# A change to a kernel

A Trainium2 kernel in raw Bass. Each change is traced through the code before it is run; then its result is given, and at the end why.

## The inputs

From the reference program:

~~~python
D_MODEL = 1024
BATCH = 1
SEQ = 256
DEPTH = 2
N_MIXERS = 2
N_MLSTM = (DEPTH + 1) // 2
N_HGRN = DEPTH // 2
CHUNK = 64
M_HEADS = 8
M_DV = D_MODEL // M_HEADS
M_DQK = M_DV // 2
M_QK = M_HEADS * M_DQK
M_V = M_HEADS * M_DV
M_PROJ = 2 * M_QK + 2 * M_V + 2 * M_HEADS
CONV_K = 4
IGATE_CAP = 15.0
HG_EXPAND = 128
HG_HEADS = D_MODEL // HG_EXPAND
HG_DK = HG_EXPAND
HG_DV = D_MODEL // HG_HEADS
HG_PROJ = 2 * HG_HEADS * HG_DK + 2 * D_MODEL
D_FF = 2816
N_EXPERTS = 8
TOP_K = 2
D_FF_EXPERT = D_FF // 2
EPS = 1e-6
NEG = -1e30
F_FLOOR = 1e-30
DEPTH_2 = 1
MEM_LEN = 256
MOBA_HEADS = 8
MOBA_HEAD_DIM = 64
MOBA_BLOCK = 256
MOBA_TOPK = 3
FOX_HEADS = 8
FOX_HEAD_DIM = 64
MEM_HEADS = 4
MEM_HEAD_DIM = 128
Q_BLOCK = 128
ROPE_THETA = 500000.0
ROPE_FRACTION_DIV = 4
N_BRANCHES = 3
D_FF_2 = ((-((-8 * D_MODEL) // 3)) + 255) // 256 * 256
NORM_EPS = 1e-6
MOBA_WIDTH = MOBA_HEADS * MOBA_HEAD_DIM
FOX_WIDTH = FOX_HEADS * FOX_HEAD_DIM
MEM_WIDTH = MEM_HEADS * MEM_HEAD_DIM
def setup_inputs(seed=0):
    out = dict(first_inputs(seed))
    for name, value in second_inputs(seed + 1).items():
        if name != "x":
            out[name + "_2"] = value
    return out
def setup_inputs(seed=0):
    import zlib
    import numpy as np
    out = dict(_drawn_inputs(seed))
    spreads = {}
    factors = {'norm1_w': 3.685,
     'norm2_w': 2.859,
     'm_i_bias': 8.0,
     'm_conv_b': 8.0,
     'm_norm_w': 6.537,
     'h_norm_w': 4.588,
     'g_q_moba_2': 4.199,
     'g_k_moba_2': 5.651,
     'g_q_fox_2': 4.697,
     'g_k_fox_2': 4.615,
     'g_q_mem_2': 8.0,
     'g_k_mem_2': 8.0,
     'g_mem_2': 5.847,
     'b_forget_2': 32.272}
    for name, (base, spread) in spreads.items():
        noise = np.random.default_rng([zlib.crc32(name.encode()), seed]).standard_normal(out[name].shape)
        drawn = base * np.exp(spread * noise) if base else spread * noise
        out[name] = jnp.asarray(drawn.astype(out[name].dtype))
    for name, factor in factors.items():
        out[name] = (out[name] * factor).astype(out[name].dtype)
    return out
~~~

## The kernel

This version passes the check below. Parts that the changes do not touch are left out, as marked.

~~~python
from contextlib import ExitStack
import numpy as np
import concourse.bass as bass
from concourse import mybir
SEQ, D = 256, 1024
KT = D // 128
TT = SEQ // 128
M_HEADS, M_DQK, M_DV = 8, 64, 128
M_QK, M_V = M_HEADS * M_DQK, M_HEADS * M_DV
H_HEADS, H_D = 8, 128
D_FF, N_EXPERTS = 2816, 8
D_GROUP = D_FF // 2
# ... lines 13 to 18 left out
N_RAW, N_HL = 3, 3
N_RAW_E = 6
UNIT = 2048
LEVELS = 7
V_NORM1, V_NORM2, V_C, V_CONVW, V_CONVB, V_MNORM, V_LB, V_HNORM, V_GMIX, V_GMEM, V_GFFN = \
    0, 16, 32, 40, 72, 80, 88, 96, 104, 112, 120
C_ID, C_CAUSAL, C_CAUSALT, C_COS, C_SIN, C_FOX, C_RANK, C_LEVEL = 0, 128, 256, 384, 400, 416, 434, 448
C_COLS = C_LEVEL + (LEVELS + 1) * 128
BRANCHES = ((0, A_HEADS, A_D, True, False), (A_HEADS, A_HEADS, A_D, True, True),
            (2 * A_HEADS, C_HEADS, C_D, False, False))
NORMED = ((0, 0, A_D, 0, 0, 0), (1, A_D, A_D, 0, 1, 1), (None, 4 * A_D + C_D, C_D, 2, 1, 2),
# ... lines 30 to 37 stand in the diff
E_TP = ((3, 6, 6), (14, 18, 18))
E_DOWN = ((7, 9), (19, 21))
E_BACK = ((8, 10), (20, 23))
# ... lines 41 to 52 left out
ATT_UNITS = (gate_units(0) + gate_units(1) + gate_units(2)
             + branch_units(0) + branch_units(1) + branch_units(2))
N_PAIRS = N_HEADS // 2
ATT_UNITS_IN = ((0, 1),) + tuple((u,) for u in range(2, 12))
ATT_INSIDE = 12
assert len(ATT_UNITS_IN) == N_PAIRS + 1 and len(ATT_UNITS) == ATT_INSIDE + 6
# ... lines 59 to 73 stand in the diff
    return 4 + h % 2
def t_bank_s(gh):
    return 2 * (gh % 2)
# ... lines 77 to 80 left out
          (9, 1): ((1, 2),), (10, 0): ((1, 3), (0, "o")), (10, 1): ((1, 4),), (11, 0): ((1, 5),), (11, 1): ((1, 6),),
          (12, 0): ((1, 7),), (12, 1): ((1, 8),), (13, 1): ((1, "o"),), (14, 1): ((0, "t"),), (16, 1): ((1, "t"),),
          (17, 1): ((1, "c"), (1, "g"))}
# ... lines 84 to 89 stand in the diff
    return 2 * ((PAIR_LEVELS + j % 2) % 4)
def h_step_bank(n):
    return 2 * ((PAIR_LEVELS + 2 + n % 2) % 4)
def shape_constants():
# ... lines 94 to 99 left out
    half = rot // 2
# ... lines 101 to 117 left out
def build(nc, t, out):
# ... lines 119 to 121 left out
    with ctx:
        ctx.enter_context(nc.allow_non_contiguous_dma(reason="small parameters"))
        def sb(name, shape, dt=fp):
            return ctx.enter_context(nc.sbuf_tensor(name, shape, dt))
        def sem(name):
            return ctx.enter_context(nc.semaphore(name))
# ... lines 128 to 131 left out
        AH = sb("AH", [128, KT, SEQ], fr)
        AL = sb("AL", [128, KT, SEQ], fr)
        HH = sb("HH", [128, 12, SEQ], fr)
        HL = sb("HL", [128, 12, SEQ], fr)
        acc = sb("acc", [128, 3, UNIT])
        GB = sb("GB", [128, 2, D])
        cst = sb("cst", [128, C_COLS])
        ones = sb("ones", [128, SEQ])
        identb = sb("identb", [128, 128], bf)
        maskb = sb("maskb", [128, 2, 128], bf)
        vec = sb("vec", [128, 128])
        adab = sb("adab", [128, 96])
        mod = sb("mod", [128, 4, KT])
        cond = sb("cond", [128, KT])
# ... lines 146 to 149 left out
        with ExitStack() as plain:
            AF = plain.enter_context(nc.sbuf_tensor("AF", [128, KT, SEQ], fp))
            TS = plain.enter_context(nc.sbuf_tensor("TS", [128, TT, D], fp))
            Z = plain.enter_context(nc.sbuf_tensor("Z", [128, 10240], fp))
# ... lines 154 to 158 left out
        ps = ctx.enter_context(nc.psum_tensor("ps", [128, 8, 512], fp))
# ... lines 160 to 178 left out
        raw_full = [sem(f"raw_full{i}") for i in range(N_RAW_E)]
        w_hi, w_lo = sem("w_hi"), sem("w_lo")
        w_used = sem("w_used")
        ada_used = sem("ada_used")
        ada_sum, gate_in, late_gate = sem("ada_sum"), sem("gate_in"), sem("late_gate")
        ps_free = sem("ps_free")
# ... lines 185 to 190 left out
        x_ready, x_part, tile_used, f_high = sem("x_ready"), sem("x_part"), sem("tile_used"), sem("f_high")
        sq_done = sem("sq_done")
        ts_ready, tp_done, a_ready = sem("ts_ready"), sem("tp_done"), sem("a_ready")
# ... lines 194 to 203 left out
        half_set, hn_half, mod_set = sem("half_set"), sem("hn_half"), sem("mod_set")
# ... lines 205 to 221 left out
        qk = Z[:, 0:2048].rearrange("p (k t) -> p k t", k=KT)
        vx = Z[:, 2048:2048 + TT * M_HEADS * 129].rearrange("p (i h e) -> p i h e", i=TT, h=M_HEADS)
        og = tok(Z[:, 4352:6400])
# ... lines 225 to 230 stand in the diff
        flatA = AF[:, :, :].rearrange("p k t -> p (k t)")
        flatT = TS[:, :, :].rearrange("p i n -> p (i n)")
        hq, hk, hb = acc[:, 0, :], acc[:, 1, :], acc[:, 2, :]
# ... lines 234 to 249 left out
        raw_at = [raw[:, i, :] for i in range(N_RAW)] + [acc[:, 0, :], acc[:, 2, :], Z[:, 2048:4096]]
# ... lines 251 to 262 left out
        ada_w = [t["ada_w"][l].rearrange("(k p) n -> k p n", p=128) for l in range(2)]
        m_in, m_out = wview(t["m_w_in"][0]), wview(t["m_w_out"][0])
# ... lines 265 to 271 left out
        class Walk:
# ... lines 273 to 278 left out
            def next_raw(self):
                s = self.slot
                self.slot = (s + 1) % self.depth
                self.uses[s] = self.uses[s] + 1
                return s, self.uses[s] * 16
# ... lines 284 to 287 left out
            def next_pair(self):
                p, b = self.pair, self.pb
                self.pair, self.pb = p + 1, (b + 1) % 4
                return p, 2 * b
# ... lines 292 to 302 left out
        E_COLS = [(512 * c, min(512, D_GROUP - 512 * c)) for c in range(3)]
        E_JOBS = [4 * E_COLS[j // 4][1] for j in range(12)] + JOBS[12:]
        LEAD = 2
        def at_least(eng, s, v):
            if not isinstance(v, int) or v > 0:
                eng.wait_ge(s, v)
        block = ctx.enter_context(nc.Block())
        @block.sync
        def _(sp):
            w = Walk()
            def load(w, src, n, view):
                slot, _ = w.next_raw()
                if slot in w.free_at:
                    s, v = w.free_at[slot]
                    sp.wait_ge(s, v)
                sp.dma_start(view(raw_at[slot][:, 0:n]), src).then_inc(raw_full[slot], 16)
                return slot
# ... lines 320 to 323 left out
            def m_unit(w, wm, k0, nk, c0, n=512):
                slot = load(w, wm[:, k0:k0 + nk, c0:c0 + n], nk * n, lambda r: r.rearrange("p (k n) -> p k n", k=nk))
                u, _ = w.next_unit()
                w.free_at[slot] = (w_lo, u + 1)
            def ada_unit(w, layer, chunk, k):
# ... lines 329 to 334 stand in the diff
                        m_unit(w, wm, k0, 4, c0 + 512 * c)
            def group(w, wg, wu, wd, side=lambda j: None):
                for c, (c0, n) in enumerate(COLS):
                    t_unit(w, wg, c0, n)
                    side(2 * c)
                    t_unit(w, wu, c0, n)
                    side(2 * c + 1)
                for c in range(2):
                    for n, (k0, nk) in enumerate(KS):
                        m_unit(w, wd, k0, nk, 512 * c)
                        side(12 + 3 * c + n)
            def expert(w, e, j0, j1, later=0):
# ... lines 347 to 349 left out
                units = [(wm, k0, 4, c0, n) for c0, n in E_COLS for wm in (wg, wu) for k0 in (0, 4)]
# ... lines 351 to 353 left out
            def half(w, names, e, side=lambda j: None):
                g, u, d = (t[n][0] for n in names)
                cut = slice(e * D_GROUP, (e + 1) * D_GROUP) if isinstance(e, int) else bass.ds(e * D_GROUP, D_GROUP)
                group(w, wview(g[:, cut]), wview(u[:, cut]), wview(d[cut, :]), side)
            for k in range(KT):
# ... lines 359 to 377 stand in the diff
            for u, unit in enumerate(units):
                unit()
                if u in H_ADA:
                    ada_unit(w, 1, 2, H_ADA.index(u))
# ... lines 382 to 396 left out
            sp.wait_ge(*w.free_at[N_RAW])
# ... lines 398 to 413 left out
            for i in range(TT):
                sp.wait_ge(out_ready, i + 2)
                sp.dma_start(out_rows[:, i, 512:D], X[:, i, 512:D]).then_inc(out_done, 16)
# ... lines 417 to 425 left out
        def _(act):
            steps = [0]
            def link(ins):
                steps[0] += 1
                ins.then_inc(act_step, 1)
                act.wait_ge(act_step, steps[0])
            act.dma_start(cst[:, C_ID:C_ID + 128], t["shape_consts"][:, C_ID:C_ID + 128]).then_inc(cst_in, 16)
# ... lines 433 to 443 left out
            act.activation(cond[:, :], vec[:, V_C:V_C + 8], ACT.Silu).then_inc(cond_set, 1)
            act.dma_start(cst[:, C_ID + 128:], t["shape_consts"][:, C_ID + 128:]).then_inc(cst_in, 16)
            def hi(w, n=UNIT):
                s, full = w.next_raw()
                u, h = w.next_unit()
                act.wait_ge(raw_full[s], full)
                at_least(act, w_used, u - N_HL + 1)
                act.activation(whi[:, h, 0:n], raw_at[s][:, 0:n], ACT.Copy).then_inc(w_hi, 1)
# ... lines 452 to 454 left out
            def skip_raw(w, n):
                for _ in range(n):
                    w.next_raw()
            roots = [0]
            def root(n, c0=0):
                roots[0] += 1
                act.wait_ge(root_in, roots[0])
                act.activation(rs[:, c0:c0 + n], rs[:, c0:c0 + n], ACT.Sqrt).then_inc(root_out, 1)
            halves_set = [0]
            def second_half(scale, shift=None, split=True):
# ... lines 465 to 468 left out
                for k in range(4):
                    src = ps[:, bank + k // 2, SEQ * (k % 2):SEQ * (k % 2) + SEQ]
                    if shift is None:
                        ins = act.activation(AF[:, 4 + k, :], src, ACT.Identity, scale=scale[:, 4 + k:5 + k])
                    else:
                        ins = act.activation(AF[:, 4 + k, :], src, ACT.Identity, bias=shift[:, 4 + k:5 + k],
                                             scale=scale[:, 4 + k:5 + k])
                if split:
# ... lines 477 to 486 stand in the diff
                        kk = 4 * q + k
                        act.activation(AH[:, kk, :], ps[:, bank + k // 2, SEQ * (k % 2):SEQ * (k % 2) + SEQ], ACT.Identity,
                                       scale=scale if isinstance(scale, float) else scale[:, kk:kk + 1]).then_inc(f_high, 1)
            def squares(src):
# ... lines 491 to 494 left out
            def first_squares(n):
                act.wait_ge(x_part, 3 * n + 1)
# ... lines 497 to 499 left out
            def second_squares(n):
                for i in range(TT):
                    act.wait_ge(x_part, 3 * n + 2 + i)
# ... lines 503 to 505 left out
            def group(w, side=lambda j: None, begin=0):
                first_unit, first_pb, done = w.unit - begin, w.pb, w.hidden
                def silu(c):
                    act.wait_ge(w_used, first_unit + 2 * c + 2)
                    at_least(act, hid_done, done + c - 1)
                    n, bank = 2 * COLS[c][1], 2 * ((first_pb + c) % 4)
                    act.activation(sil[:, c % 2, 0:n], ps[:, bank, 0:n], ACT.Silu).then_inc(silu_done, 1)
                for j in range(begin, 18):
                    hi(w, JOBS[j])
                    side(j)
                    if 3 <= j <= 13 and j % 2:
                        silu((j - 3) // 2)
                w.hidden = done + 6
                for _ in range(8):
                    w.next_pair()
# ... lines 521 to 528 left out
            def expert(v, e, tiles):
                first = v.unit - LEAD
                banks = [2 * ((v.pb + i) % 4) for i in range(E_PAIRS)]
                def silu(c):
                    act.wait_ge(w_used, first + 4 * c + 2)
# ... lines 534 to 630 left out
            def take(order):
                for kind in order:
                    if kind == "a":
                        skip_raw(w, 1)
                    else:
                        hi(w)
# ... lines 637 to 643 left out
            act.activation(rows[:, 3, :], rows[:, 3, :], ACT.Ln, bias=1.0).then_inc(g_act, 1)
            take(M_BEFORE[5:7])
            act.wait_ge(g_vec, 2)
            act.activation(rows[:, 7, :], rows[:, 7, :], ACT.Exp, scale=-1.0).then_inc(g_act, 1)
            take(M_BEFORE[7:9])
            for q in range(2):
                act.wait_ge(conv_done, q + 1)
                act.activation(qk[:, 4 * q:4 * q + 4, :], qk[:, 4 * q:4 * q + 4, :], ACT.Silu).then_inc(qk_silu, 1)
                take(M_BEFORE[9 + 2 * q:11 + 2 * q])
            def values_out(c):
# ... lines 654 to 660 left out
                act.sem_inc(ps_free, 1)
# ... lines 662 to 664 left out
            def output_gate(c):
                act.wait_ge(w_used, 10 + 2 * c)
                act.activation(og[:, :, 512 * c:512 * c + 512], ps[:, 6:8, :], ACT.Tanh, scale=0.5).then_inc(ogs_set, 1)
                act.wait_ge(ogs_set, c + 1)
                act.sem_inc(ps_free, 1)
# ... lines 670 to 679 left out
            for slot in range(M_HEADS + 1):
                if slot in (3, 7):
                    output_gate(slot // 4)
                if slot < M_HEADS:
# ... lines 684 to 688 left out
                    act.activation(em[:, h % 2, 256:384], ps[:, bank, 256:384], ACT.Exp, bias=gcol[:, 1, h:h + 1],
                                   scale=-1.0).then_inc(m_exp, 1)
                if slot == M_HEADS - 1:
                    root(8)
# ... lines 693 to 718 stand in the diff
            group(w, skip_ada, LEAD)
            act.wait_ge(h_vec, 1)
            act.activation(lbc[:, 0:8], lbc[:, 0:8], ACT.Exp).then_inc(h_act, 1)
# ... lines 722 to 725 left out
            act.dma_start(GB[:, 1, :], t["ada_b"][1:2, 5 * D:6 * D].to_broadcast([128, D])).then_inc(late_gate, 16)
# ... lines 727 to 735 left out
            def forget_out(c):
                src = h_unit_pair(2 * c)
                cut = slice(1024 * c, 1024 * c + 1024)
                if c == 0:
                    act.wait_ge(l_mm, H_STEPS.index((0, "c")) + 1)
                act.activation(flatA[:, cut].rearrange("p (b n) -> p b n", b=2), src, ACT.Sigmoid)
                act.activation(hk[:, cut].rearrange("p (b n) -> p b n", b=2), src, ACT.Sigmoid, scale=-1.0).then_inc(u_free, 1)
                act.wait_ge(u_free, 2 * c + 1)
                act.wait_ge(h_vec, 2)
                for k in range(4 * c, 4 * c + 4):
                    one = slice(SEQ * k, SEQ * k + SEQ)
                    ins = act.activation(flatA[:, one], flatA[:, one], ACT.Identity, bias=lbc[:, k:k + 1],
                                         scale=lbc[:, 8 + k:9 + k])
# ... lines 749 to 752 left out
            def query_out(c):
                src = h_unit_pair(2 * c + 1)
                act.activation(hq[:, 1024 * c:1024 * c + 1024].rearrange("p (b n) -> p b n", b=2), src, ACT.Silu)\
                   .then_inc(u_free, 1)
            def value_out(c):
                src = h_unit_pair(4 + c)
                act.activation(hv[:, :, 512 * c:512 * c + 512], src, ACT.Copy).then_inc(u_free, 1)
            def gate_out(c):
                src = h_unit_pair(6 + c)
                act.activation(og[:, :, 512 * c:512 * c + 512], src, ACT.Silu).then_inc(u_free, 1)
# ... lines 763 to 926 left out
        def _(pe):
            w = Walk()
            stage = [0]
            def pair(w):
                p, bank = w.next_pair()
                at_least(pe, ps_free, p - 3)
                return bank
# ... lines 934 to 956 left out
            def m_unit(w, bank, k0, nk, kts, sh=AH, sl=AL, s0=0, n=512, tiles=TT, t0=0, between=lambda: None,
                       by_tile=False):
                u, h = w.next_unit()
                if sh is AH:
                    input_half(k0 // 4)
                pe.wait_ge(w_lo, u + 1)
                wh = whi[:, h, 0:nk * n].rearrange("p (k n) -> p k n", k=nk)
                wl = wlo[:, h, 0:nk * n].rearrange("p (k n) -> p k n", k=nk)
                for i in range(tiles):
                    for k in range(nk):
                        kk = k0 + k
                        cut = slice(128 * (t0 + i), 128 * (t0 + i + 1))
                        ins = three(ps[:, bank + i, 0:n], sh[:, s0 + kk, cut], sl[:, s0 + kk, cut], wh[:, k, :], wl[:, k, :],
                                    kk == 0, kk == kts - 1)
                    if i == 0:
                        between()
                        if by_tile:
                            ins.then_inc(tile_used, 1)
                ins.then_inc(w_used, 1)
            def m_matrix(w, chunks, by_tile=False):
                for c in range(chunks):
                    bank = pair(w)
                    for k0 in (0, 4):
                        m_unit(w, bank, k0, 4, KT, by_tile=by_tile and c == chunks - 1 and k0 == 4)
            def keep_busy(w, n, bank=None):
                if bank is None:
                    at_least(pe, ps_free, w.pair - 3)
                    bank = 2 * w.pb
                for _ in range(n):
                    pe.matmul(ps[:, bank, 0:SEQ], ident, ones[:, :], start=True, stop=True)
            def transposes(w, before=0):
                stage[0] += 1
                keep_busy(w, before)
                for q in range(2):
                    pe.wait_ge(ts_ready, 2 * stage[0] - 1 + q)
# ... lines 992 to 1002 left out
            def ada_cols(bank, c0, sums, n0, n):
                for f in range(n):
                    ins = pe.matmul(ps[:, bank, c0 + f:c0 + f + 1], sums[:, n0 + 128 * f:n0 + 128 * (f + 1)],
                                    ones[:, 0:1], start=True, stop=True)
                return ins
            def ada_rows(bank, sums, n0):
                for c in range(2):
# ... lines 1010 to 1029 stand in the diff
                        if c == 0:
                            pe.wait_ge(hid_done, done + min(6, (k0 + nk + 1) // 2))
                        m_unit(w, bank, k0, nk, FT, HH, HL, by_tile=c == 1 and k0 == KS[-1][0])
                w.hidden = done + 6
# ... lines 1034 to 1043 left out
            def expert(w, e, tiles):
                def hidden_tp(bank, c):
                    pe.wait_ge(e_prod, 3 * e + c + 1)
                    for b in range(E_COLS[c][1] // 128):
                        for j in range(tiles):
                            c0 = SEQ * (b % 2) + 128 * j
# ... lines 1050 to 1154 left out
            pe.transpose(ps[:, bank + 1, 0:96], TS[0:96, 1, 128:256], cst[0:96, C_ID:C_ID + 96]).then_inc(rows_t, 1)
# ... lines 1156 to 1158 left out
            pe.wait_ge(ada_used, 6)
            keep_busy(w, 8)
            pe.wait_ge(ada_used, 8)
            ada_cols(ada_bank, 0, acc[:, 0, :], 0, 16).then_inc(ada_sum, 1)
# ... lines 1163 to 1178 left out
            for r, row in ((0, 5), (1, 7)):
                for i in range(TT):
                    ins = pe.transpose(ps[:, bank, 16 * r + 8 * i:16 * r + 8 * i + 8], rows[:, row, 128 * i:128 * (i + 1)],
                                       cst[0:8, C_ID:C_ID + 8])
            ins.then_inc(col_tp, 1)
            m_matrix(w, 1)
            def m_scores(h):
# ... lines 1186 to 1200 stand in the diff
                at_least(pe, head_out, h - 1)
                pe.wait_ge(m_pt, h + 1)
                p = pt[:, h % 2, :]
# ... lines 1204 to 1207 left out
            def m_gate_half(n):
                c, k0, i = n // 4, 4 * (n // 2 % 2), n % 2
                if i == 0:
                    if k0 == 0:
                        p, _ = w.next_pair()
                        if c:
                            pe.wait_ge(ps_free, p)
# ... lines 1215 to 1230 left out
            for slot in range(M_HEADS + 1):
# ... lines 1232 to 1237 left out
                if slot == M_HEADS - 1:
                    p, _ = w.next_pair()
                    pe.wait_ge(ps_free, p)
                    pe.wait_ge(ada_used, 16)
                    ada_rows(6, acc[:, 1, :], 0).then_inc(ada_sum, 1)
                if slot >= 1:
# ... lines 1244 to 1273 stand in the diff
            transposes(w, 16)
            keep_busy(w, 4)
# ... lines 1276 to 1278 left out
            def level_product(c, s):
# ... lines 1280 to 1285 left out
                else:
                    pe.wait_ge(l_kq, H_UPDATES.index((c, s)) + 1)
# ... lines 1288 to 1295 left out
            def value_product(c):
                n, last = H_STEPS.index((c, "o")), H_STEPS.index((c, 8))
                bank = h_step_bank(n)
                pe.wait_ge(l_free[n % 2], n // 2)
                pe.wait_ge(l_free[last % 2], last // 2 + 1)
                pe.wait_ge(l_free[(last + 1) % 2], (last + 1) // 2)
# ... lines 1302 to 1319 left out
            def gate_sums(c):
# ... lines 1321 to 1323 left out
                sums, n0 = ((acc[:, 1, :], 0), (late_sums, 1024))[c]
# ... lines 1325 to 1552 left out
        def _(dve):
# ... lines 1554 to 1556 left out
            def link(ins):
                steps[0] = steps[0] + 1
                ins.then_inc(vec_step, 1)
                dve.wait_ge(vec_step, steps[0])
# ... lines 1561 to 1563 left out
            def free(w, ins):
                w.next_pair()
                ins.then_inc(ps_free, 1)
                dve.wait_ge(ps_free, w.pair)
            def bank_of(w):
                return 2 * w.pb
            def lo(w, n=UNIT):
                s, _ = w.next_raw()
                u, h = w.next_unit()
                dve.wait_ge(w_hi, u + 1)
                dve.tensor_tensor(wlo[:, h, 0:n], raw_at[s][:, 0:n], whi[:, h, 0:n].bitcast(fp), ALU.subtract)\
                   .then_inc(w_lo, 1)
            def los(w, k):
                for _ in range(k):
                    lo(w)
            def ada_unit(w, sums, k):
                s, full = w.next_raw()
                at_least(dve, ada_used, w.ada)
                dve.wait_ge(raw_full[s], full)
                if k == 0:
                    ins = dve.tensor_scalar(sums, raw_at[s], cond[:, 0:1], None, ALU.mult)
                else:
# ... lines 1586 to 1591 stand in the diff
                    link(dve.tensor_scalar(m, ss[:, c0:c0 + n], 1.0 / width, EPS, ALU.mult, ALU.add))
                else:
                    link(dve.scalar_tensor_tensor(m, ss[:, 2:4], 1.0 / width, first, ALU.mult, ALU.add))
                dve.reciprocal(y, m).then_inc(root_in, 1)
                counts["root"] += 1
                dve.wait_ge(root_out, counts["root"])
# ... lines 1598 to 1601 left out
            counts = dict(half=0, set=0, high=0, root=0, sq=0, ts=0, tp=0, a=0)
            def normalise(src, by_parts=False):
                counts["sq"] += 2
                dve.wait_ge(sq_done, counts["sq"])
                if by_parts:
                    first = nt[:, 2:4]
                    link(dve.tensor_scalar(first, ss[:, 0:2], 1.0 / D, EPS, ALU.mult, ALU.add))
                    counts["sq"] += 2
                    dve.wait_ge(sq_done, counts["sq"])
# ... lines 1611 to 1613 left out
                for q in range(2):
                    for i in range(TT):
                        cut = slice(512 * q, 512 * q + 512)
# ... lines 1617 to 1624 stand in the diff
                        kk = 4 * q + k
                        dve.wait_ge(f_high, counts["high"] + 2 * (k // 2) + 2)
                        ins = dve.scalar_tensor_tensor(AL[:, kk, :], ps[:, bank + k // 2, SEQ * (k % 2):SEQ * (k % 2) + SEQ],
                                                       scale if isinstance(scale, float) else scale[:, kk:kk + 1],
                                                       AH[:, kk, :].bitcast(fp), ALU.mult, ALU.subtract)
                    counts["high"] += 4
                    ins.then_inc(a_ready, 1)
                    counts["a"] += 1
# ... lines 1633 to 1640 stand in the diff
                    if q:
                        counts["half"] += 1
                        counts["set"] += 1
                        dve.wait_ge(half_set, counts["set"])
                        assert w.pair == FEATURE_PAIRS[counts["half"] - 1]
                        w.next_pair()
                        dve.sem_inc(ps_free, 1)
# ... lines 1648 to 1652 left out
                    dve.wait_ge(tp_done, counts["tp"])
                    bank = bank_of(w)
                    for k in range(4):
                        kk = 4 * q + k
                        src = ps[:, bank + k // 2, SEQ * (k % 2):SEQ * (k % 2) + SEQ]
# ... lines 1658 to 1673 left out
                dve.wait_ge(a_ready, counts["a"])
            def norm_scale(scale_cols, norm_cols):
                link(dve.scalar_tensor_tensor(scl, scale_cols, 1.0, norm_cols, ALU.add, ALU.mult))
            def residual(w, c, used, gate=None, tile=None, s=None):
# ... lines 1678 to 1709 left out
                dve.sem_inc(ps_free, 1)
            def out_matrix(w, ahead, tile, units=(2, 4), ready=0):
                first = w.unit - LEAD - ready
                los(w, 2 - ready)
                residual(w, 0, first + units[0], GB[:, 0, :], s=x_part)
                ahead()
                residual(w, 1, first + units[1], GB[:, 0, :], tile, x_part)
            def columns(w, m0, layer, f0):
                bank = bank_of(w)
                free(w, dve.tensor_tensor(mod[:, m0:m0 + 2, :], ps[:, bank, 0:16].rearrange("p (a k) -> p a k", a=2),
                                          adab[:, 48 * layer + f0:48 * layer + f0 + 16].rearrange("p (a k) -> p a k", a=2),
                                          ALU.add))
# ... lines 1722 to 1735 stand in the diff
                n = 2 * COLS[c][1]
                free(w, dve.tensor_tensor(hid[:, c % 2, 0:n], sil[:, c % 2, 0:n], ps[:, bank + 1, 0:n], ALU.mult))
                hh = HH[:, 2 * c:2 * c + n // SEQ, :].rearrange("p k t -> p (k t)")
                hl = HL[:, 2 * c:2 * c + n // SEQ, :].rearrange("p k t -> p (k t)")
                link(dve.tensor_copy(hh, hid[:, c % 2, 0:n]))
# ... lines 1741 to 1758 stand in the diff
                            side(1, j)
                        evac_d(w, unit, 1, gate, None, None)
                        between()
                    else:
                        if not last:
                            los(w, LEAD)
                        evac_d(w, unit, 1, gate, tiles, s)
                w.hidden = done + 12
                return w
# ... lines 1768 to 1773 left out
            dve.tensor_copy(vec[:, :], ps[:, 0, 0:128]).then_inc(vec_set, 1)
# ... lines 1775 to 1783 left out
            dve.tensor_copy(identb[:, :], ident)
            dve.tensor_copy(maskb[:, :, :], cst[:, C_CAUSAL:C_CAUSAL + 256].rearrange("p (a n) -> p a n", a=2))\
# ... lines 1786 to 1793 stand in the diff
            dve.wait_ge(ada_sum, 1)
            columns(w, 0, 0, 0)
            norm_scale(mod[:, 1, :], vec[:, V_NORM1:V_NORM1 + 8])
# ... lines 1797 to 1805 left out
            dve.scalar_tensor_tensor(rows[:, 2, :], rows[:, 1, :], -1.0, rows[:, 1, :], ALU.mult, ALU.max).then_inc(g_vec, 1)
            take(M_BEFORE[4:6])
            dve.wait_ge(g_act, 1)
            link(dve.scalar_tensor_tensor(rows[:, 4, :], rows[:, 1, :], 0.0, rows[:, 3, :], ALU.min, ALU.subtract))
# ... lines 1810 to 1815 stand in the diff
                dve.wait_ge(w_used, 2 * q + 2)
                bank = bank_of(w)
# ... lines 1818 to 1840 left out
            dve.sem_inc(ps_free, 1)
# ... lines 1842 to 1863 left out
            def norm_heads(c):
                counts["sq"] += 1
                dve.wait_ge(sq_done, counts["sq"])
# ... lines 1867 to 1873 left out
            for slot in range(M_HEADS + 1):
# ... lines 1875 to 1880 left out
                if slot == M_HEADS - 1:
                    norm_heads(0).then_inc(hn_half, 1)
                take(M_SLOTS[slot])
            w.next_pair(), w.next_pair()
            dve.wait_ge(ada_sum, 2)
            dve.wait_ge(gate_in, 32)
# ... lines 1887 to 1907 stand in the diff
            dve.tensor_tensor(lbc[:, 0:8], vec[:, V_LB:V_LB + 8], vec[:, V_LB:V_LB + 8], ALU.subtract)\
               .then_inc(h_vec, 1)
            def first_columns():
# ... lines 1911 to 1917 stand in the diff
            link(dve.reciprocal(lbc[:, 8:16], lbc[:, 0:8]))
            link(dve.tensor_tensor(lbc[:, 0:8], lbc[:, 0:8], lbc[:, 8:16], ALU.mult))
            link(dve.tensor_tensor(lbc[:, 0:8], lbc[:, 0:8], lbc[:, 0:8], ALU.subtract))
            both(dve.tensor_scalar(lbc[:, 8:16], lbc[:, 0:8], -1.0, 1.0, ALU.mult, ALU.add), h_vec, 2)
            def decays(c):
                dve.wait_ge(f_set, c + 1)
                link(dve.tensor_scalar(h_decay(0, c), h_decay(0, c), F_FLOOR, None, ALU.max))
                for j in range(6):
                    two = h_decay(j, c).rearrange("p (n two) -> p n two", two=2)
                    link(dve.tensor_tensor(h_decay(j + 1, c), two[:, :, 0], two[:, :, 1], ALU.mult))
            def level_update(c, s):
# ... lines 1929 to 1949 left out
                dve.tensor_tensor(right, right, over_left.to_broadcast([128, n, b]), ALU.mult).then_inc(l_kq, 1)
            def level_mask(c, s):
# ... lines 1952 to 1957 left out
                c0 = C_LEVEL + 128 * (LEVELS - s)
# ... lines 1959 to 2157 left out
            def expert(v, e, tiles):
                first = v.unit - LEAD
                def product(c):
                    dve.wait_ge(e_silu, 3 * e + c + 1)
                    dve.wait_ge(w_used, first + 4 * c + 4)
                    _, _ = v.next_pair()
# ... lines 2164 to 2513 left out
~~~

## The check

Each version is built for the chip and then run in the instruction-level simulator with its race detector on. The run must end, and the outputs must be finite and agree with the reference within bounds. A version can fail by a data race, a semaphore race, a deadlock, NaN or inf, wrong values, a read of memory that it has not written, or a refusal by the build. The simulator fills memory that was never written with NaN and refuses most reads of bytes that still belong to an earlier tile.

## Change 1, to the kernel above

~~~diff
--- before.py
+++ after.py
@@ -30,8 +30,8 @@
           (3, 2 * A_D, A_D, 1, 0, 3), (4, 3 * A_D, A_D, 1, 1, 4), (6, 4 * A_D, C_D, 2, 0, 6))
 NORM_BEHIND = {entry[5]: n for n, entry in enumerate(NORMED)}
 PAIR_HEADS = 2 + 2 + 1 + 2 + 2 + 1 + 2 + 1
-PAIR_FFN = PAIR_HEADS + 2 + 2 + 2 + 2
-PAIR_LEVELS = PAIR_FFN + 16 + 1 + 2
+PAIR_FFN = PAIR_HEADS + 2 + 1 + 2 + 2
+PAIR_LEVELS = PAIR_FFN + 16 + 2 + 2
 PAIR_MOE = PAIR_LEVELS + 2 + 2 + 1 + 2 + 1 + 2
 E_PAIRS = 16
 E_GU = ((1, 2, 5), (12, 13, 16))
@@ -59,15 +59,14 @@
 def att_bank(u):
     return 6 if u < ATT_INSIDE else (0, 2, 6)[(u - ATT_INSIDE) % 3]
 FEATURE_TPS = (2, 4, 6, 8, 10, 12, 14, 22, 24)
-FEATURE_PAIRS = (3, PAIR_HEADS + 1, PAIR_FFN - 1, PAIR_FFN + 16 + 1 + 1,
+FEATURE_PAIRS = (3, PAIR_HEADS + 1, PAIR_FFN - 1, PAIR_LEVELS - 1,
                  PAIR_MOE - 7, PAIR_MOE + E_PAIRS * N_EXPERTS + 1, PAIR_MOE + E_PAIRS * N_EXPERTS + 2 + 2 + 1,
                  PAIR_FFN2 - 5, PAIR_FFN2 - 1)
 M_BEFORE = "wwaawwwwwwawawaa"
-M_SLOTS = ("a", "aw", "aw", "a", "aw", "a", "aw", "", "")
-M_AFTER = "aaa"
+M_SLOTS = ("a", "aw", "a", "aw", "a", "aw", "w", "", "")
 M_HALVES = ((0, 1), (2,), (3,), (4,), (5,), (6,), (7,), ())
-M_STREAM = M_BEFORE + "".join(M_SLOTS) + M_AFTER
-assert M_STREAM.count("a") == 16 and M_STREAM.count("w") == 14
+M_STREAM = M_BEFORE + "".join(M_SLOTS)
+assert M_STREAM.count("a") == 12 and M_STREAM.count("w") == 14
 def m_bank_s(h):
     return 2 * (h % 2)
 def m_bank_o(h):
@@ -84,6 +83,7 @@
 H_STEPS = tuple(step for at in sorted(H_PLAN) for step in H_PLAN[at])
 H_ADA = (2, 3, 4, 5, 9, 10, 13, 15)
 FFN_ADA = (0, 2, 4, 6, 8, 12, 14, 16)
+GATE_ADA = (3, 5, 7, 9)
 H_UPDATES = tuple(step for step in H_STEPS if step[1] in range(1, 9))
 assert len(H_ADA) == len(FFN_ADA) == 8
 def h_unit_bank(j):
@@ -225,6 +225,7 @@
         em = Z[:, 6400:7168].rearrange("p (b n) -> p b n", b=2)
         pt = Z[:, 7168:7936].rearrange("p (b n) -> p b n", b=2)
         rows = Z[0:8, 7936:7936 + 8 * SEQ].rearrange("p (r t) -> p r t", r=8)
+        high_row = Z[64:72, 7936 + 6 * SEQ:7936 + 7 * SEQ]
         hv = tok(Z[:, 2048:4096])
         at = Z[:, 6400:8448].rearrange("p (g n) -> p g n", g=16)
         ax = Z[:, 8448:9472].rearrange("p (h n) -> p h n", h=H_HEADS)
@@ -329,6 +330,11 @@
                 slot = load(w, ada_w[layer][k, :, chunk * UNIT:(chunk + 1) * UNIT], UNIT, lambda r: r)
                 w.ada += 1
                 w.free_at[slot] = (ada_used, w.ada)
+            def ada_two(w, layer, c0, m):
+                src = ada_w[layer][2 * m:2 * m + 2, :, c0:c0 + D].rearrange("k p n -> p k n")
+                slot = load(w, src, UNIT, lambda r: r.rearrange("p (k n) -> p k n", k=2))
+                w.ada += 1
+                w.free_at[slot] = (ada_used, w.ada)
             def m_matrix(w, wm, c0, chunks, kts=KT):
                 for c in range(chunks):
                     for k0 in range(0, kts, 4):
@@ -359,19 +365,25 @@
                 ada_unit(w, 0, 0, k)
             units = [lambda c=c: t_unit(w, m_in, 256 * c, 256) for c in range(4)]
             units += [lambda m=m: m_unit(w, m_in, 4 * (m % 2), 4, 2 * M_QK + 512 * (m // 2)) for m in range(8)]
-            units += [lambda m=m: m_unit(w, m_out, 4 * (m % 2), 4, 512 * (m // 2)) for m in range(4)]
+            units += [lambda m=m: m_unit(w, m_out, 4 * (m // 2), 4, 512 * (m % 2)) for m in range(4)]
             taken = 0
             for kind in M_STREAM:
-                if kind == "a":
-                    ada_unit(w, 0, w.ada // 8, w.ada % 8)
+                if kind == "a" and w.ada < 16:
+                    ada_unit(w, 0, 1, w.ada - 8)
+                elif kind == "a":
+                    ada_two(w, 0, 4 * D, w.ada - 16)
                 else:
                     units[taken]()
                     taken += 1
             for unit in units[taken:]:
                 unit()
+            def ffn_ada(e, j):
+                if j in FFN_ADA:
+                    ada_unit(w, 1, e, FFN_ADA.index(j))
+                if e == 0 and j in GATE_ADA:
+                    ada_two(w, 0, 5 * D, GATE_ADA.index(j))
             for e in range(2):
-                half(w, ("ffn_w_gate", "ffn_w_up", "ffn_w_down"), e,
-                     lambda j: ada_unit(w, 1, e, FFN_ADA.index(j)) if j in FFN_ADA else None)
+                half(w, ("ffn_w_gate", "ffn_w_up", "ffn_w_down"), e, lambda j: ffn_ada(e, j))
             units = [lambda c=c: t_unit(w, h_in, 256 * c, 256) for c in (4, 5, 0, 1, 6, 7, 2, 3)]
             units += [lambda m=m: m_unit(w, h_in, 4 * (m % 2), 4, 2 * D + 512 * (m // 2)) for m in range(8)]
             units += [lambda m=m: m_unit(w, h_out, 4 * (m // 2), 4, 512 * (m % 2)) for m in range(4)]
@@ -477,10 +489,10 @@
                     link(ins)
                     ins = act.activation(AH[:, 4:8, :], AF[:, 4:8, :], ACT.Copy)
                 ins.then_inc(half_set, 1)
-            def features_high(scale):
+            def features_high(scale, qs=(0, 1)):
                 n = halves_set[0]
-                halves_set[0] += 1
-                for q in range(2):
+                halves_set[0] += qs[-1]
+                for q in qs:
                     act.wait_ge(tp_done, FEATURE_TPS[n] - 1 + q)
                     bank = 2 * ((FEATURE_PAIRS[n] - 1 + q) % 4)
                     for k in range(4):
@@ -693,26 +705,30 @@
                 take(M_SLOTS[slot])
                 if slot >= 3:
                     squares_of(slot - 3)
-            take(M_AFTER)
             squares_of(M_HEADS - 2)
+            features_high(vec[:, V_MNORM:V_MNORM + 8], (0,))
             squares_of(M_HEADS - 1)
             root(8, 8)
-            features_high(vec[:, V_MNORM:V_MNORM + 8])
             his(w, 2)
+            features_high(vec[:, V_MNORM:V_MNORM + 8], (1,))
             def skip_ada(j):
                 if j in FFN_ADA:
                     skip_raw(w, 1)
+            def skip_first(j):
+                skip_ada(j)
+                if j in GATE_ADA:
+                    skip_raw(w, 1)
             for j in range(LEAD):
                 hi(w)
-                skip_ada(j)
+                skip_first(j)
                 if j == 0:
                     first_squares(0)
             second_squares(0)
             second_half(scl, mod[:, 2, :])
             act.dma_start(GB[:, 0, :], t["ada_b"][1:2, 2 * D:3 * D].to_broadcast([128, D])).then_inc(gate_in, 16)
             w.pair, w.pb = PAIR_FFN, PAIR_FFN % 4
-            group(w, skip_ada, LEAD)
-            w.next_pair()
+            group(w, skip_first, LEAD)
+            w.next_pair(), w.next_pair()
             for j in range(LEAD):
                 hi(w)
                 skip_ada(j)
@@ -1010,20 +1026,13 @@
                     ins = pe.matmul(ps[:, bank + c, :], ones[:, 0:128], sums[:, n0 + 512 * c:n0 + 512 * (c + 1)],
                                     start=True, stop=True)
                 return ins
-            def ada_gates(w, which):
-                for g in which:
-                    bank = pair(w)
-                    if g == 1:
-                        ada_cols(bank, 0, acc[:, 1, :], 1024, 8)
-                        ada_cols(bank, 8, acc[:, 2, :], 0, 8).then_inc(ada_sum, 1)
-                    else:
-                        ada_rows(bank, acc[:, 1 + g // 2, :], 512 * g).then_inc(ada_sum, 1)
-            def group(w):
+            def group(w, between=lambda: None):
                 done = w.hidden
                 for c, (_, n) in enumerate(COLS):
                     bank = pair(w)
                     t_unit(w, bank, n)
                     t_unit(w, bank + 1, n)
+                between()
                 for c in range(2):
                     bank = pair(w)
                     for k0, nk in KS:
@@ -1186,15 +1195,16 @@
                 bank = m_bank_s(h)
                 at_least(pe, m_pt, h - 1)
                 ro, kt = 64 * (h % 2), h // 2
-                pick = cst[0:8, C_ID + h:C_ID + h + 1].to_broadcast([8, 128])
-                M = rows[:, 6, :]
+                r0 = 64 - ro
+                pick = cst[r0:r0 + 8, C_ID + r0 + h:C_ID + r0 + h + 1].to_broadcast([8, 128])
+                M = high_row if r0 else rows[:, 6, :]
+                q, k = qk[ro:ro + 64, kt, :], qk[ro:ro + 64, 4 + kt, :]
                 pe.matmul(ps[:, bank, 0:256], pick, M, start=True, stop=False)
+                pe.matmul(ps[:, bank + 1, 0:256], k[:, 0:128], q, start=True, stop=True)
                 pe.matmul(ps[:, bank, 0:128], identb[:, :], maskb[:, 1, :], start=False, stop=True)
                 pe.matmul(ps[:, bank, 256:384], pick, M[:, 128:256], start=True, stop=False)
-                pe.matmul(ps[:, bank, 256:384], identb[:, :], maskb[:, 1, :], start=False, stop=True)
-                q, k = qk[ro:ro + 64, kt, :], qk[ro:ro + 64, 4 + kt, :]
-                pe.matmul(ps[:, bank + 1, 0:256], k[:, 0:128], q, start=True, stop=True)
-                pe.matmul(ps[:, bank + 1, 256:384], k[:, 128:256], q[:, 128:256], start=True, stop=True)\
+                pe.matmul(ps[:, bank + 1, 256:384], k[:, 128:256], q[:, 128:256], start=True, stop=True)
+                pe.matmul(ps[:, bank, 256:384], identb[:, :], maskb[:, 1, :], start=False, stop=True)\
                   .then_inc(m_sc, 1)
             def m_values(h):
                 bank = m_bank_o(h)
@@ -1244,30 +1254,38 @@
                     m_values(slot - 1)
             assert w.pair == PAIR_HEADS
             stage[0] += 1
-            for q in range(2):
-                bank = pair(w)
-                if q:
-                    keep_busy(w, 6, 0)
-                    pe.wait_ge(ts_ready, 2 * stage[0])
-                else:
-                    pe.wait_ge(hn_half, 1)
+            head_banks = pair(w), pair(w)
+            sum_bank = pair(w)
+            first_bank = pair(w)
+            def normed_half(q):
+                bank = head_banks[q]
                 for k in range(4):
                     for i in range(TT):
                         ins = pe.transpose(ps[:, bank + k // 2, SEQ * (k % 2) + 128 * i:SEQ * (k % 2) + 128 * (i + 1)],
                                            TS[:, i, 512 * q + 128 * k:512 * q + 128 * (k + 1)], ident)
                 ins.then_inc(tp_done, 1)
-            pe.wait_ge(ps_free, PAIR_HEADS)
-            keep_busy(w, 5)
+            pe.wait_ge(hn_half, 1)
+            normed_half(0)
+            keep_busy(w, 7, first_bank)
             new_input()
-            m_matrix(w, 1)
-            pe.wait_ge(ada_used, 24)
-            ada_gates(w, (1, 2))
-            m_matrix(w, 1, by_tile=True)
+            m_unit(w, first_bank, 0, 4, KT)
+            second_bank = pair(w)
+            m_unit(w, second_bank, 0, 4, KT)
+            pe.wait_ge(ts_ready, 2 * stage[0])
+            normed_half(1)
+            pe.wait_ge(ada_used, 20)
+            ada_cols(sum_bank, 0, acc[:, 1, :], 1024, 8)
+            ada_cols(sum_bank, 8, acc[:, 2, :], 0, 8).then_inc(ada_sum, 1)
+            m_unit(w, first_bank, 4, 4, KT)
+            m_unit(w, second_bank, 4, 4, KT, by_tile=True)
             transposes(w, 12)
             keep_busy(w, 4)
             new_input()
             assert w.pair == PAIR_FFN
-            group(w)
+            def second_gate():
+                pe.wait_ge(ada_used, 29)
+                ada_rows(pair(w), acc[:, 2, :], 1024).then_inc(ada_sum, 1)
+            group(w, second_gate)
             pe.wait_ge(ada_used, 32)
             ada_cols(pair(w), 0, acc[:, 0, :], 0, 16).then_inc(ada_sum, 1)
             group(w)
@@ -1586,6 +1604,18 @@
                     ins = dve.scalar_tensor_tensor(sums, raw_at[s], cond[:, k:k + 1], sums, ALU.mult, ALU.add)
                 ins.then_inc(ada_used, 1)
                 w.ada += 1
+            def ada_two(w, sums, m):
+                s, full = w.next_raw()
+                at_least(dve, ada_used, w.ada)
+                dve.wait_ge(raw_full[s], full)
+                two = raw_at[s].rearrange("p (k n) -> p k n", k=2)
+                if m == 0:
+                    link(dve.tensor_scalar(sums, two[:, 0, :], cond[:, 0:1], None, ALU.mult))
+                else:
+                    link(dve.scalar_tensor_tensor(sums, two[:, 0, :], cond[:, 2 * m:2 * m + 1], sums, ALU.mult, ALU.add))
+                dve.scalar_tensor_tensor(sums, two[:, 1, :], cond[:, 2 * m + 1:2 * m + 2], sums, ALU.mult, ALU.add)\
+                   .then_inc(ada_used, 1)
+                w.ada += 1
             def root(n, width, c0=0, first=None):
                 m, y, s = ms[:, c0:c0 + n], rs[:, c0:c0 + n], nt[:, c0:c0 + n]
                 if first is None:
@@ -1617,8 +1647,8 @@
                         ins = dve.tensor_scalar(TS[:, i, cut], src[:, i, cut], rs[:, i:i + 1], None, ALU.mult)
                     ins.then_inc(ts_ready, 1)
                 counts["ts"] += 2
-            def features_low(w, scale):
-                for q in range(2):
+            def features_low(w, scale, qs=(0, 1)):
+                for q in qs:
                     counts["tp"] += 1
                     bank = bank_of(w)
                     for k in range(4):
@@ -1633,8 +1663,9 @@
                     dve.wait_ge(a_ready, counts["a"])
                     w.next_pair()
                     dve.sem_inc(ps_free, 1)
-                assert w.pair == FEATURE_PAIRS[counts["half"]] + 1
-                counts["half"] += 1
+                if qs[-1]:
+                    assert w.pair == FEATURE_PAIRS[counts["half"]] + 1
+                    counts["half"] += 1
             def to_features(w, scale, shift=None, split=True):
                 for q in range(2):
                     counts["tp"] += 1
@@ -1722,14 +1753,6 @@
             def gate_rows(which, bank):
                 return dve.tensor_tensor(GB[:, which, :].rearrange("p (b n) -> p b n", b=2), ps[:, bank:bank + 2, :],
                                          GB[:, which, :].rearrange("p (b n) -> p b n", b=2), ALU.add)
-            def ada_gates(w, n, layer, which):
-                for g in which:
-                    dve.wait_ge(ada_sum, n + g)
-                    if g == 1:
-                        columns(w, 2, layer, 24)
-                        continue
-                    dve.wait_ge(gate_in, 32 * (layer + 1))
-                    free(w, gate_rows(g // 2, bank_of(w)))
             def evac_t(w, c, done):
                 dve.wait_ge(silu_done, done + c + 1)
                 bank = bank_of(w)
@@ -1741,18 +1764,22 @@
                 dve.tensor_tensor(hl, hid[:, c % 2, 0:n], hh.bitcast(fp), ALU.subtract).then_inc(hid_done, 1)
             def evac_d(w, first_unit, c, gate, tile, s):
                 residual(w, c, first_unit + 12 + 3 * (c + 1), gate, tile if c else None, s)
-            def group_from(w, first, first_unit, done, side, gate, tile, s):
+            def group_from(w, first, first_unit, done, side, gate, tile, s, hidden_out):
                 for j in range(first, 18):
                     lo(w, JOBS[j])
                     side(j)
                     if 3 <= j <= 13 and j % 2:
                         evac_t(w, (j - 3) // 2, done)
+                    if j == 13:
+                        hidden_out()
                 evac_d(w, first_unit, 0, gate, tile, s)
-            def groups(w, gate, tiles, s, side=lambda e, j: None, last=False, between=lambda: None):
+            def groups(w, gate, tiles, s, side=lambda e, j: None, last=False, between=lambda: None,
+                       hidden_out=lambda: None):
                 first_unit, done = w.unit - LEAD, w.hidden
                 for e in range(2):
                     unit = first_unit + 18 * e
-                    group_from(w, 2, unit, done + 6 * e, lambda j: side(e, j), gate, None, (None, s)[e])
+                    group_from(w, 2, unit, done + 6 * e, lambda j: side(e, j), gate, None, (None, s)[e],
+                               (hidden_out, lambda: None)[e])
                     if e == 0:
                         for j in range(2):
                             lo(w, JOBS[j])
@@ -1786,8 +1813,10 @@
                .then_inc(consts_set, 1)
             def take(order):
                 for kind in order:
-                    if kind == "a":
-                        ada_unit(w, acc[:, w.ada // 8, :], w.ada % 8)
+                    if kind == "a" and w.ada < 16:
+                        ada_unit(w, acc[:, 1, :], w.ada - 8)
+                    elif kind == "a":
+                        ada_two(w, acc[:, 2, 0:D], w.ada - 16)
                     else:
                         lo(w)
             take(M_BEFORE[0:1])
@@ -1810,6 +1839,7 @@
             link(dve.tensor_tensor_scan(rows[:, 2, :], ones[0:8, :], rows[:, 4, :], 0.0, ALU.mult, ALU.add))
             link(dve.scalar_tensor_tensor(rows[:, 5, :], rows[:, 0, :], 15.0, rows[:, 2, :], ALU.mult, ALU.subtract))
             link(dve.tensor_tensor_scan(rows[:, 6, :], ones[0:8, :], rows[:, 5, :], 0.0, ALU.mult, ALU.max))
+            dve.tensor_copy(high_row, rows[:, 6, :])
             dve.tensor_tensor(rows[:, 7, :], rows[:, 2, :], rows[:, 6, :], ALU.add).then_inc(g_vec, 1)
             take(M_BEFORE[6:7])
             def convolve(q):
@@ -1887,21 +1917,24 @@
             free(w, gate_rows(0, 6))
             m_divide(M_HEADS - 1)
             dve.sem_inc(heads_done, 1)
+            features_low(w, vec[:, V_MNORM:V_MNORM + 8], (0,))
             gate_heads(1)
             counts["ts"] += 2
             norm_heads(1).then_inc(ts_ready, 2)
-            features_low(w, vec[:, V_MNORM:V_MNORM + 8])
-            take(M_AFTER)
+            los(w, 2)
+            features_low(w, vec[:, V_MNORM:V_MNORM + 8], (1,))
             def ffn_ada(e, j):
                 if j in FFN_ADA:
                     ada_unit(w, acc[:, e, :], FFN_ADA.index(j))
+                if e == 0 and j in GATE_ADA:
+                    ada_two(w, acc[:, 2, D:2 * D], GATE_ADA.index(j))
+            dve.wait_ge(ada_sum, 3)
+            columns(w, 2, 0, 24)
             def ffn_start():
-                ada_gates(w, 2, 0, (1, 2))
-                lo(w)
-                ffn_ada(0, 0)
-                lo(w)
-                ffn_ada(0, 1)
-            out_matrix(w, ffn_start, 1)
+                for j in range(LEAD):
+                    lo(w)
+                    ffn_ada(0, j)
+            out_matrix(w, ffn_start, 1, units=(3, 4), ready=2)
             norm_scale(mod[:, 3, :], vec[:, V_NORM2:V_NORM2 + 8])
             normalise(X, True)
             to_features(w, scl, mod[:, 2, :])
@@ -1911,7 +1944,10 @@
                 dve.wait_ge(ada_sum, 5)
                 columns(w, 0, 1, 0)
                 norm_scale(mod[:, 1, :], vec[:, V_NORM1 + 8:V_NORM1 + 16])
-            w = groups(w, GB[:, 1, :], 3, x_part, side=ffn_ada, between=first_columns)
+            def second_gate():
+                dve.wait_ge(ada_sum, 4)
+                free(w, gate_rows(1, bank_of(w)))
+            w = groups(w, GB[:, 1, :], 3, x_part, side=ffn_ada, between=first_columns, hidden_out=second_gate)
             normalise(X, True)
             to_features(w, scl, mod[:, 0, :])
             dve.wait_ge(h_act, 1)
~~~

### Trace

1. Hunks in order, without judgement.
- Constants: `PAIR_FFN` drops one, `PAIR_LEVELS` takes `+ 2 + 2`, `FEATURE_PAIRS[3]` is restated.
- `M_SLOTS` is re-dealt, `M_AFTER` goes, `GATE_ADA` is new.
- `high_row` is a view of Z on partitions 64 to 72.
- Sync queue: `ada_two` loads; `m_out` order becomes k-half first; gate loads ride in FFN group 0.
- ScalarE: `features_high` takes `qs` and is split around `squares_of(7)`, `root` and `his`; `skip_first`; two `next_pair`.
- TensorE: `ada_gates` goes, `between` in `group`, scores reordered with another row tile, head output section interleaved.
- VectorE: `ada_two`, `features_low(qs)`, `hidden_out`, the copy into `high_row`, `out_matrix(..., units=(3, 4), ready=2)`.

2. Pair numbers. `PAIR_HEADS` = 13. TensorE takes 13 and 14 (head halves), 15 (`sum_bank`), 16 (`first_bank`), 17 (`second_bank`), then 18 and 19 in `transposes`: 20 = `PAIR_FFN`, so its assertion holds. FFN uses 6+1+2+1+8 = 18, plus 2 for transposes, giving 40. The old total was 21+19 = 40, so later banks stay where they were.

3. Banks for 13 to 19 are 2, 4, 6, 0, 2, 4, 6. Is every one free when written?
- Pair 13, banks 2-3, held head 7's scores. `pe.wait_ge(m_pt, h + 1)` in `m_values(7)` puts the reads first.
- Pair 14, banks 4-5: `m_divide(7)` reads the head output. `normed_half(1)` follows `pe.wait_ge(ts_ready, 2 * stage[0])`, incremented by `norm_heads(1)` after `m_divide(7)`.
- Pair 15, bank 6, last held `ada_rows(6, ...)`, numbered pair 12. Its own wait is only `ps_free` ≥ 12, one too few. Pair 16's wait of 13 comes earlier in the queue than any write to bank 6, and 13 comes from `free(w, gate_rows(0, 6))`. That covers it.
- Pair 16, banks 0-1, held head 6's scores, covered by `m_pt` ≥ 7.
- Pair 17 waits for `ps_free` ≥ 14, given by `features_low(..., (0,))`; 18 needs 15 (second half) and 19 needs 16 (`columns`).

4. VectorE's pair count: 13, q0 makes 14, q1 makes 15; the assertion wants `FEATURE_PAIRS[1] + 1` = 15. `columns(w, 2, 0, 24)` then reads bank 6 and leaves 16; the residuals read banks 0 and 2. All agree with TensorE. ScalarE's banks are 2*((14-1+q)%4) = 2 and 4, with `tp_done` waits 3 and 4; `halves_set` adds 0 then 1.

5. Can the split halves deadlock? TensorE reaches `normed_half(0)` on `ps_free` 13 and `hn_half`, both before ScalarE's `features_high` q0 matters. VectorE increments `head_out` in `m_divide(7)` before q0, so `squares_of(7)` can run, then `root(8, 8)` answers `norm_heads(1)`. `his(w, 2)` handles units 14 and 15, wanting `w_used` ≥ 12 and 13. Thirteen is unit 12, needing only half 0 of the input and `w_lo` 13, produced in slot 5. Unit 13 needs `w_lo` 14 (slot 6) and `ps_free` 14. TensorE then gets `ts_ready`, given before `los(w, 2)`. Units 14 and 15 need that `los` and q1. No cycle appears.

6. Slots: `M_BEFORE` holds 10 w and 6 a; `M_SLOTS` adds 4 w and 6 a, so 14 and 12. Unit 10 is split in slot 1, 11 in slot 3, 12 in slot 5, 13 in slot 6. If the halves of `M_HALVES` run in their slots, as the names say (lines 1232 to 1237 are left out), units 10 and 11 are used in slots 3-4 and 5-6. Unit 13's `w_used` ≥ 11 is met by slot 4.

7. Unit order. Loads are (k0=0,c0), (0,c1), (4,c0), (4,c1); TensorE calls first 0, second 0, first 4, second 4. `first` = 16-2-2 = 12; residual 0 waits for 15 (unit 14) and residual 1 for 16. Between the halves of one accumulation, `normed_half(1)` writes banks 4-5 and `ada_cols` bank 6, so no start flag clears banks 0-3. `new_input` and `input_half` are left out, and only their visible call order can be checked.

8. `ada_used`: 8, then 16 in slot 1, 20 in slot 5. In FFN group 0, j = 0, 2, 3, 4, 5, 6, 7, 8, 9 bring it to 29 at the last gate load, and 12, 14, 16 to 32. Waits of 16, 20, 29 and 32 match. Queue, ScalarE skips and VectorE use the same j; 40 raw slots in total, as before.

9. `ada_two` reads one raw slot as two 1024-column halves with `cond` columns 2m and 2m+1. The first op is linked before the second reads `sums`, and the next call waits on `ada_used`. `acc[:, 2, D:2 * D]` is a fresh region beside the `[0:D]` that `ada_cols` read.

10. `second_gate`: TensorE does it after six column pairs, as pair 26. VectorE does it at j == 13 after `evac_t(5)`, also 26. At that point VectorE has done j = 9, so `ada_used` 29 is available and `ada_sum` reaches 4. `gate_in` 32 was already waited for, so the bias in GB[:, 1] is present, and `free` waits for the sum before `evac_d` reads it. ScalarE's second group starts at +10, as does TensorE's.

11. Scores. For even h, r0 = 64: `pick` is column 64+h of the identity on rows 64 to 72, selecting row h of `high_row`; both operands start at 64, a legal row tile. The k·q matmul uses rows 0 to 64. The Trainium skill's PSUM page warns that TensorE writes from different row tiles into one bank collide. Here `pick` writes `bank` and k·q writes `bank + 1`. The `identb` matmul uses all rows and shares the pick's row group. Does the second start flag hurt? It clears bank bits after columns 0:128 have had their mask added, and nothing adds there again. The final `identb` carries `m_sc`; the TensorE page says matmuls complete in program order, so k·q is finished too.

12. `high_row` bytes: Z columns 9472 to 9728, beyond `ax`, on partitions that `rows` does not use. VectorE writes them after a linked scan. The copy has no increment of its own, but the next instruction increments `g_vec`, VectorE is strict FIFO, and ScalarE's exponential on row 7 follows `g_vec` 2. TensorE's transposes of row 7 precede the scores. Row 7's sum has both inputs on quadrant 0, so the two-quadrant hang does not apply.

13. AH: q0 overwrites it after `tp_done` 3, behind TensorE's last gate matmul. Where `squares_of(7)` puts its products is left out.

14. Weighing. Counts, banks, slots and semaphore values agree on all four engines. The riskiest new access is TensorE's read of `high_row` in another row tile, closed by the `g_vec` increment on the instruction after the copy and by k·q going to `bank + 1`. The remaining doubt lies in left-out lines. The forecast is that it passes.

Verdict before the run: it passes the check (chance of passing: 86 in 100).

### Result

The version passed the check. It also gave the right result on a Trainium2 chip.

## Why change 1 passed

A near version deadlocked:

~~~text
DeadlockException: Deadlock detected!
simulate(): machine quiescent with 19 timeline(s) still parked — deadlock:
  core 0 I-124: parked on SemWait { wait: SyncWait { sync_type: semaphore, id: 107, ant_name: Some("w_lo"), wait_mode: sem_ge_imm, wait_value: Some(15), wait_reg: None }, receive_overhead_ns: 0 }
  core 0 I-2779: parked on SemWait { wait: SyncWait { sync_type: semaphore, id: 113, ant_name: Some("ps_free"), wait_mode: sem_ge_imm, wait_value: Some(14), wait_reg: None }, receive_overhead_ns: 12 }
[cut]
~~~

From that version to this one:

~~~diff
--- before.py
+++ after.py
@@ -1257,5 +1257,5 @@
             head_banks = pair(w), pair(w)
             sum_bank = pair(w)
-            out_banks = pair(w), pair(w)
+            first_bank = pair(w)
             def normed_half(q):
                 bank = head_banks[q]
@@ -1267,8 +1267,9 @@
             pe.wait_ge(hn_half, 1)
             normed_half(0)
-            keep_busy(w, 7, out_banks[0])
+            keep_busy(w, 7, first_bank)
             new_input()
-            m_unit(w, out_banks[0], 0, 4, KT)
-            m_unit(w, out_banks[1], 0, 4, KT)
+            m_unit(w, first_bank, 0, 4, KT)
+            second_bank = pair(w)
+            m_unit(w, second_bank, 0, 4, KT)
             pe.wait_ge(ts_ready, 2 * stage[0])
             normed_half(1)
@@ -1276,6 +1277,6 @@
             ada_cols(sum_bank, 0, acc[:, 1, :], 1024, 8)
             ada_cols(sum_bank, 8, acc[:, 2, :], 0, 8).then_inc(ada_sum, 1)
-            m_unit(w, out_banks[0], 4, 4, KT)
-            m_unit(w, out_banks[1], 4, 4, KT, by_tile=True)
+            m_unit(w, first_bank, 4, 4, KT)
+            m_unit(w, second_bank, 4, 4, KT, by_tile=True)
             transposes(w, 12)
             keep_busy(w, 4)
~~~

The fragile place is where TensorE claims `second_bank`. `pair` holds the queue until `ps_free` reaches p - 3, and this pair is number 17, so the wait is for 14. VectorE gives that fourteenth increment only at the end of `features_low(..., (0,))`, which first waits for `f_high`. ScalarE's `features_high(..., (0,))` raises that only after waiting for `tp_done`, which `normed_half(0)` raises on TensorE itself. The claim must therefore stand behind `normed_half(0)`.

Here it does: the claims before it are pairs 13 to 16, and the highest wait, 13, is met by `free(w, gate_rows(0, 6))`, which VectorE runs before `features_low`. `second_bank = pair(w)` comes after `normed_half(0)` and after the first `m_unit`.

The near version had `out_banks = pair(w), pair(w)` ahead of `normed_half(0)`. TensorE then waited for 14 before producing what leads to 14. The message shows I-2779 parked on `ps_free` ≥ 14, which fits that second claim. I-124, parked on `w_lo` ≥ 15, is likely the sync queue's load waiting for unit 14's slot: VectorE's `los(w, 2)` comes only after `features_low(..., (0,))`, so it follows from the same stop. The rule comes from the code (`at_least(pe, ps_free, p - 3)` on an in-order queue); the message confirms it.

The trace in hindsight. The forecast was right, by the right cause. Steps 3 and 5 decided it: pair 17 waits for 14, while `normed_half(0)` is reached on 13.

Step 8 is false in "40 raw slots in total": 40 is the ada loads alone (8 + 12 + 12 + 8); with 16 mixer and 36 FFN units the slots number 92 to the end of that FFN.

Step 6 rested on left-out lines for the gate halves, steps 7 and 13 on `new_input`, `input_half` and `squares_of`. Step 12 closed the `high_row` read although TensorE's wait before the column transposes is not printed. The simulator's pass settles these for the simulator, and the run on the chip gave the right result.

To carry over. When bank claims that wait on a free count are gathered ahead of the work, compute each claim's wait value and check that the increment reaching it does not depend on an instruction behind the claim on the same queue.
